# A change to a kernel

A Trainium2 kernel in raw Bass. Each change is traced through the code before it is run; then its result is given, and at the end why.

## The inputs

From the reference program:

~~~python
D_MODEL = 1024
BATCH = 1
SEQ = 512
DEPTH = 1
HEAD_DIM = 64
SWA_Q_HEADS = 8
SWA_KV_HEADS = 2
SWA_WINDOW = 128
FOX_HEADS = 8
BLOCK = 128
ROPE_THETA = 10000.0
N_EXPERTS = 32
TOP_K = 4
D_FF_EXPERT = D_MODEL
SWIGLU_LIMIT = 7.0
SWIGLU_ALPHA = 1.702
EPS = 1e-6
NEG = -1e30
ATTN_SCALE = HEAD_DIM ** -0.5
SWA_Q_W = SWA_Q_HEADS * HEAD_DIM
SWA_KV_W = SWA_KV_HEADS * HEAD_DIM
FOX_W = FOX_HEADS * HEAD_DIM
IN_SPLITS = (SWA_Q_W, SWA_KV_W, SWA_KV_W, FOX_W, FOX_W, FOX_W, FOX_HEADS, 2 * D_MODEL)
IN_W = SWA_Q_W + 2 * SWA_KV_W + 3 * FOX_W + FOX_HEADS + 2 * D_MODEL
kernel_name = "hybrid_swa_sink_fox_moe_block"
_drawn_inputs = setup_inputs
def setup_inputs(seed: int = 0) -> dict:
    key = jax.random.key(seed)
    ks = jax.random.split(key, 24)
    f32 = jnp.float32
    def nrm(k, shape, scale):
        return jax.random.normal(k, shape, f32) * scale
    L = DEPTH
    return {
        "x": nrm(ks[0], (BATCH, SEQ, D_MODEL), 1.0),
        "positions": (jnp.arange(SEQ, dtype=jnp.int32)[None, :]
                      + jax.random.randint(ks[1], (BATCH, 1), 0, 4096, dtype=jnp.int32)),
        "norm1_g": 1.0 + nrm(ks[2], (L, D_MODEL), 0.02),
        "w_in": nrm(ks[3], (L, D_MODEL, IN_W), D_MODEL ** -0.5),
        "b_forget": 3.0 + nrm(ks[4], (L, FOX_HEADS), 0.5),
        "b_gate": nrm(ks[5], (L, 2 * D_MODEL), 0.02),
        "q_norm_swa": 1.0 + nrm(ks[6], (L, HEAD_DIM), 0.02),
        "k_norm_swa": 1.0 + nrm(ks[7], (L, HEAD_DIM), 0.02),
        "sinks": nrm(ks[8], (L, SWA_Q_HEADS), 0.5),
        "q_norm_fox": 1.0 + nrm(ks[9], (L, HEAD_DIM), 0.02),
        "k_norm_fox": 1.0 + nrm(ks[10], (L, HEAD_DIM), 0.02),
        "w_o_swa": nrm(ks[11], (L, SWA_Q_W, D_MODEL), SWA_Q_W ** -0.5),
        "w_o_fox": nrm(ks[12], (L, FOX_W, D_MODEL), FOX_W ** -0.5),
        "w_out": nrm(ks[13], (L, D_MODEL, D_MODEL), D_MODEL ** -0.5),
        "norm2_g": 1.0 + nrm(ks[14], (L, D_MODEL), 0.02),
        "w_router": nrm(ks[15], (L, D_MODEL, N_EXPERTS), D_MODEL ** -0.5),
        "b_router": nrm(ks[16], (L, N_EXPERTS), 0.01),
        "w_gate_up": nrm(ks[17], (L, N_EXPERTS, D_MODEL, 2 * D_FF_EXPERT), D_MODEL ** -0.5),
        "b_gate_up": nrm(ks[18], (L, N_EXPERTS, 2 * D_FF_EXPERT), 0.01),
        "w_down": nrm(ks[19], (L, N_EXPERTS, D_FF_EXPERT, D_MODEL), D_FF_EXPERT ** -0.5),
        "b_down": nrm(ks[20], (L, N_EXPERTS, D_MODEL), 0.01),
    }
def setup_inputs(seed=0):
    import zlib
    import numpy as np
    out = dict(_drawn_inputs(seed))
    spreads = {}
    factors = {'b_gate': 4.408,
     'q_norm_swa': 3.457,
     'k_norm_swa': 3.969,
     'sinks': 31.057,
     'k_norm_fox': 3.563,
     'b_gate_up': 8.0,
     'b_down': 8.0}
    for name, (base, spread) in spreads.items():
        noise = np.random.default_rng([zlib.crc32(name.encode()), seed]).standard_normal(out[name].shape)
        drawn = base * np.exp(spread * noise) if base else spread * noise
        out[name] = __import__('jax').numpy.asarray(drawn.astype(out[name].dtype))
    for name, factor in factors.items():
        out[name] = (out[name] * factor).astype(out[name].dtype)
    return out
~~~

## The kernel

This version passes the check below. Parts that the changes do not touch are left out, as marked.

~~~python
from contextlib import ExitStack
import numpy as np
import concourse.bass as bass
from concourse import mybir
F32 = mybir.dt.float32
F32R = mybir.dt.float32r
BF16 = mybir.dt.bfloat16
I32 = mybir.dt.int32
ALU = mybir.AluOpType
ACT = mybir.ActivationFunctionType
AX = mybir.AxisListType
P = 128
HD = 64
ROPE_THETA = 10000.0
TOP_K = 4
LIMIT = 7.0
ALPHA = 1.702
EPS = 1e-6
NEG = -1e30
SCALE = HD ** -0.5
GW = 256
GROUP = 32
N_GROUPS = 3
SLOTS = GROUP * N_GROUPS
MAGIC = 12582912.0
TWO_PI = 2.0 * np.pi
# ... lines 27 to 29 left out
def bc(ap, axis, n):
    new = ap.unsqueeze(axis)
    shape = list(new.shape)
    shape[axis] = n
    return new.broadcast_to(shape)
def hybrid_block(nc, x, positions, norm1_g, w_in, b_forget, b_gate, q_norm_swa, k_norm_swa, sinks,
                 q_norm_fox, k_norm_fox, w_o_swa, w_o_fox, w_out, norm2_g, w_router, b_router,
                 w_gate_up, b_gate_up, w_down, b_down, out):
    T, D = x.shape[1:]
    NB, KD = T // P, D // P
    HF = b_forget.shape[1]
    HQ = sinks.shape[1]
    QW, FW = HQ * HD, HF * HD
    KV = (w_in.shape[2] - QW - 3 * FW - HF - 2 * D) // (2 * HD)
    KVW = KV * HD
    QKV = QW + 2 * KVW + 3 * FW
    E, F = w_gate_up.shape[1], w_down.shape[2]
    F2 = 2 * F
    assert (NB, KD, HQ, HF, KV, E, F, QKV) == (4, 8, 8, 8, 2, 32, 1024, 2304)
    KA, VA, QF = QW, QW + KVW, QW + 2 * KVW
    KF, VF = QF + FW, QF + 2 * FW
    FL, GATE = QKV, QKV + HF
    SWA_H, FOX_H = HQ + KV, 2 * HF
    N_QKV, N_GATE, N_O, N_OUT = QKV // GW, 2 * D // GW, D // GW, D // GW
    G_GATE, G_O = N_QKV, N_QKV + N_GATE
    G_OUT = G_O + N_O
    G_END = G_OUT + N_OUT
    SMALL, N_SMALL = 2 * GROUP, E // 2
    MAX_EXTRA = T * TOP_K // SMALL - 1
    LEVELS = -(-T // SMALL) - 1
    ITEMS = 2 * E + 2
    PAIRS = E // 2 - 1
    MAX_PAIRS = PAIRS + -(-MAX_EXTRA // 2)
    stage_waits = []
    total = [0, 0]
    for g in range(G_END):
        total[g % 2] += 32 if G_O <= g < G_OUT else 16
        stage_waits.append(total[g % 2])
    with ExitStack() as ctx:
# ... lines 69 to 71 left out
            def __init__(self, size):
                self.start, self.end = Region.top, Region.top + size
                self.at = self.start
                Region.top = self.end
                assert self.end <= nc.sbuf_usable_end, (self.end, nc.sbuf_usable_end)
            def rewind(self, offset=0):
                self.at = self.start + offset
            def put(self, name, shape, dt=F32):
                size = int(np.prod(shape[1:])) * (2 if dt == BF16 else 4)
                t = nc.alloc_sbuf_tensor_at(name, shape, dt, offset=self.at)
                self.at += (size + 31) // 32 * 32
                assert self.at <= self.end, (name, self.at - self.end)
                return t
        K = 1024
        stage, hold = Region(48 * K), Region(48 * K)
        xreg, r1, r2, work, const = Region(16 * K), Region(32 * K), Region(36 * K), Region(10 * K), Region(17 * K)
        st_w = stage.put("st_w", [P, 2, KD, GW])
        st_h = stage.put("st_h", [P, 2, KD, GW], F32R)
        st_l = stage.put("st_l", [P, 2, KD, GW], F32R)
        stage.rewind(16 * K)
        qa_lo = stage.put("qa_lo", [P, HQ // 2, T])
        stage.rewind(32 * K)
        qa_hi = stage.put("qa_hi", [P, HQ // 2, T])
        stage.rewind()
        gu_tail = stage.put("gu_tail", [P, 2, F2])
        wdn = stage.put("wdn", [P, 4, 2, D])
        gates_T = hold.put("gates_T", [P, 2 * KD, T])
        o_tok = hold.put("o_tok", [P, NB, QW + FW])
        hold.rewind()
        gu_head = hold.put("gu_head", [P, 6, F2])
        hold.rewind()
        hn_tok = hold.put("hn_tok", [P, NB, D])
        bgu_rows = hold.put("bgu_rows", [E, F2])
        vec_rows = hold.put("vec_rows", [32, P])
        wfl = hold.put("wfl", [P, KD, 32])
        wfl_hl = hold.put("wfl_hl", [P, KD, 64], F32R)
        flT = hold.put("flT", [64, T])
        assert hold.at <= hold.start + 32 * K
        hold.rewind(32 * K)
# ... lines 111 to 114 left out
        hT_h = r1.put("hT_h", [P, KD, T], F32R)
        hT_l = r1.put("hT_l", [P, KD, T], F32R)
# ... lines 117 to 126 left out
        tok = r2.put("tok", [P, NB, QKV])
# ... lines 128 to 166 left out
        HN = SWA_H + FOX_H
# ... lines 168 to 261 left out
        ps = ctx.enter_context(nc.psum_tensor("ps", [P, 8, 512], F32))
# ... lines 263 to 267 left out
        h2_dram = nc.dram_tensor("h2_dram", (T, D), F32, kind="Internal").ap()
# ... lines 269 to 271 left out
        w_in_v = w_in[0].rearrange("(k p) n -> p k n", p=P)
# ... lines 273 to 277 left out
        def sem(name):
            return ctx.enter_context(nc.semaphore(name))
# ... lines 280 to 288 left out
        hT_ps, hT_hi, hT_ready = sem("hT_ps"), sem("hT_hi"), sem("hT_ready")
        rows_ps, vcol_ready, bgu_ready = sem("rows_ps"), sem("vcol_ready"), sem("bgu_ready")
        split_hi, split_lo = sem("split_hi"), sem("split_lo")
        group_done, group_out = sem("group_done"), sem("group_out")
        wfl_hi, wfl_ready, fl_ps = sem("wfl_hi"), sem("wfl_ready"), sem("fl_ps")
        flT_ps, flT_ready = sem("flT_ps"), sem("flT_ready")
# ... lines 295 to 329 left out
        def groups(i):
            return N_GROUPS - i % 2
        def groups_before(i):
            return 3 * i - i // 2
        def lists_before(i):
            return 2 * i - i // 2
        def bigs_before(i):
            return i - i // 2
        def counted(per_pair, at, pair):
            return at if pair is None else pair * per_pair + at
        def gu_chunk(k):
            return gu_head[:, k, :] if k < 6 else gu_tail[:, k - 6, :]
        units = [(c, b, h) for c in range(NB) for b in (0, 1) for h in range(8)]
        NU = len(units)
        QKT = [(s, j) for s in range(4) for j in range((HQ // 2, KV, HF // 2, HF // 2)[s])]
        QKT_BANK = (4, 5, 2, 3)
        def wide_q(fox, h):
            return qf_wide[:, h] if fox else (qa_lo, qa_hi)[h // 4][:, h % 4]
        def turned(s, j):
            bank = ps[:, QKT_BANK[QKT.index((s, j)) % 4], :]
            if s % 2:
                return [((None, kaT, None, kfT)[s][:, j, :], bank, 1.0 if s < 2 else g_fx[:, 1:2])]
            out = []
            for a in (0, 1):
                rows = slice(a * HD, (a + 1) * HD)
                out.append((wide_q(s == 2, 2 * j + a)[rows, :], bank[rows, :], 1.0 if s < 2 else g_fx[rows, 0:1]))
            return out
        def width(n):
            c, fox, _ = units[n]
            return (c + 1) * P if fox else min(c + 1, 2) * P
        block = ctx.enter_context(nc.Block())
        @block.sync
        def _(sp):
            for c in range(NB):
                sp.dma_start(x_tok[:, c, :], x_v[:, c, :]).then_inc(x_in[c], 16)
            for g in range(G_END):
                if g >= 2:
                    sp.wait_ge(split_lo, g - 1)
                dst, s = st_w[:, g % 2], stage_in[g % 2]
                if g < G_O:
                    c0 = g * GW if g < G_GATE else GATE + (g - G_GATE) * GW
                    sp.dma_start(dst, w_in_v[:, :, c0:c0 + GW]).then_inc(s, 16)
                elif g < G_OUT:
                    c0 = (g - G_O) * GW
                    sp.dma_start(dst[:, 0:4], w_oa_v[:, :, c0:c0 + GW]).then_inc(s, 16)
                    sp.dma_start(dst[:, 4:8], w_ob_v[:, :, c0:c0 + GW]).then_inc(s, 16)
                else:
                    c0 = (g - G_OUT) * GW
                    sp.dma_start(dst, w_out_v[:, :, c0:c0 + GW]).then_inc(s, 16)
                if g == 0:
                    sp.dma_start(wfl[:, :, 0:HF], w_in_v[:, :, FL:FL + HF]).then_inc(wfl_in, 16)
                if g == 1:
                    sp.dma_start(bf_bc[:, :], b_forget[0].partition_broadcast(P)).then_inc(small_in, 16)
# ... lines 383 to 393 left out
            def load_gu(e, k):
                src = w_gu_v[e, k] if isinstance(e, int) else w_gu_v[bass.ds(e, 1), k].rearrange("a p n -> (a p) n")
                sp.dma_start(gu_chunk(k), src).then_inc(gu_in[k], 16)
            def load_dn(e, j):
                src = w_dn_v[e, j] if isinstance(e, int) else w_dn_v[bass.ds(e, 1), j].rearrange("a p k n -> (a p) k n")
                sp.dma_start(wdn[:, j, :, :], src).then_inc(dn_in[j], 16)
            sp.wait_ge(m_sum, KD)
            for k in range(6):
                load_gu(0, k)
            sp.wait_ge(split_lo, G_END)
            for k in range(6, KD):
                load_gu(0, k)
            sp.wait_ge(group_done, G_END)
            for j in (0, 1):
                load_dn(0, j)
# ... lines 409 to 418 left out
            def gu_free(k, i, pair=None):
                if k < KD - 1:
                    sp.wait_ge(gu_used[k], counted(2, i, pair))
                else:
                    sp.wait_ge(bank_done, counted(5, groups_before(i), pair))
# ... lines 424 to 443 left out
        def _(pool):
            steps = [0]
            def then(ins):
                steps[0] += 1
                ins.then_inc(pool_step, 1)
                pool.wait_ge(pool_step, steps[0])
# ... lines 450 to 495 left out
            for c in range(NB):
                pool.wait_ge(hs_var, c + 1)
                g.tensor_tensor(hs_r[:, c, :], hs_sum[:, c, :], minus_half[:, c, :], ALU.pow).then_inc(hs_rstd, 1)
            pool.wait_ge(group_done, G_O)
            for half in (0, 1):
                other = slice((1 - half) * HD, (2 - half) * HD)
                for part in (qa_lo, qa_hi):
                    g.memset(part[other, half::2, :], 0.0).then_inc(q_zeroed, 1)
            for half in (0, 1):
                other = slice((1 - half) * HD, (2 - half) * HD)
                g.memset(qf_wide[other, half::2, :], 0.0).then_inc(q_zeroed, 1)
            pool.wait_ge(group_done, G_END)
            g.iota(slot_i[:, 0, :], pattern=[[GROUP, 2], [0, 2], [1, GROUP]], base=0, channel_multiplier=0)
            then(g.iota(slot_i[:, 1, :], pattern=[[0, 4], [1, GROUP]], base=2 * GROUP, channel_multiplier=0))
# ... lines 510 to 512 left out
            def gather(small):
                g.indirect_dma_start(out=xg_a[:, :], out_offset=None, in_=h2_rows[:, :],
                                     in_offset=bass.IndirectOffsetOnAxis(ap=idx_g[:, 0:1], axis=0)).then_inc(xg_in, 16)
                if not small:
                    g.indirect_dma_start(out=xg_b[:, :], out_offset=None, in_=h2_rows[:, :],
                                         in_offset=bass.IndirectOffsetOnAxis(ap=idx_g[0:HD, 1:2], axis=0)).then_inc(xg_in, 16)
# ... lines 519 to 563 left out
        def _(act):
# ... lines 565 to 573 left out
            def split_high(g):
                act.wait_ge(stage_in[g % 2], stage_waits[g])
                if g >= 2:
                    act.wait_ge(group_done, g - 1)
                sc.copy(st_h[:, g % 2], st_w[:, g % 2]).then_inc(split_hi, 1)
            split_high(0)
            act.wait_ge(wfl_in, 16)
            act.wait_ge(consts, 1)
            sc.copy(wfl_hl[:, :, 0:32], wfl[:, :, :]).then_inc(wfl_hi, 1)
            act.wait_ge(vcol_ready, 1)
            for k in range(KD):
                act.wait_ge(hT_ps, k + 1)
                sc.activation(hT_h[:, k, :], ps[:, k % 4, :], ACT.Identity,
                              scale=vcol[:, k:k + 1]).then_inc(hT_hi, 1)
            split_high(1)
            for g in range(G_GATE):
                if g >= 1:
                    split_high(g + 1)
                act.wait_ge(group_done, g + 1)
                sc.copy(tok[:, :, g * GW:(g + 1) * GW],
                        ps[:, g % 2 * 2:g % 2 * 2 + 2, :].rearrange("p b (c n) -> p (b c) n", c=2)).then_inc(group_out, 1)
            for g in range(G_GATE, G_O):
                c = g - G_GATE
                split_high(g + 1)
                if g == G_O - 1:
                    act.wait_ge(c_ps, 1)
                    sc.activation(c_hi[:, :], ps[:, 7, :], ACT.Copy, scale=-1.0 / SCALE)
                    for r in (0, 64):
                        ins = sc.activation(c_rows[r:r + 32, :], ps[r:r + 32, 7, :], ACT.Copy, scale=-1.0 / SCALE)
                    ins.then_inc(c_hi_ready, 1)
                if c < NB:
                    act.wait_ge(group_out, G_GATE)
                    if c >= 1:
                        act.wait_ge(sq_read, c)
                    sc.activation(sq[:, 0:SWA_H * HD], tok[:, c, 0:SWA_H * HD], ACT.Square)
                    sc.activation(sq[:, SWA_H * HD:], tok[:, c, QF:QF + FOX_H * HD], ACT.Square).then_inc(heads_sq, 1)
                if c == 0:
                    act.wait_ge(ang_ready, 1)
                    sc.activation(sin_t[:, :, :], ang[:, :, :], ACT.Sin)
                    sc.activation(cos_t[:, :, :], ang[:, :, :], ACT.Sin, scale=0.5).then_inc(sin_ready, 1)
                if c == 4:
                    act.wait_ge(fl_abs, 1)
                    sc.activation(fl_a[:, :, :], fl_a[:, :, :], ACT.Exp, scale=-1.0).then_inc(fl_exp, 1)
                    act.wait_ge(fl_exp, 1)
                    sc.activation(fl_a[:, :, :], fl_a[:, :, :], ACT.Ln, bias=1.0).then_inc(fl_ln, 1)
                act.wait_ge(group_done, g + 1)
                for d in (0, 1):
                    j = 2 * c + d
                    ins = sc.activation(gates_T[:, j, :], ps[:, g % 2 * 2 + d, :], ACT.Sigmoid,
                                        bias=vcol[:, 16 + j:17 + j])
                ins.then_inc(group_out, 1)
            sc.activation(snk[:, :], zeros[:, 0:HQ], ACT.Exp)
            for n in range(1, len(QKT), 2):
# ... lines 627 to 631 left out
            for n in range(NU):
# ... lines 633 to 638 left out
                if n % 16 == 9:
                    act.wait_ge(snk_in, n // 16 + 1)
                    sc.activation(snk[:, :], snk[:, :], ACT.Exp).then_inc(snk_exp, 1)
            for k in range(KD):
                act.wait_ge(oT_ps, k + 1)
                sc.copy(oT_h[:, k, :], ps[:, k, :]).then_inc(oT_hi, 1)
            split_high(G_O + 1)
            for g in range(G_O, G_OUT):
                if g > G_O:
                    split_high(g + 1)
                for j in (2 * (g - G_O), 2 * (g - G_O) + 1):
                    act.wait_ge(m_sum, j + 1)
                    sc.copy(mT_h[:, j, :], merge_s[:, j % 2, :]).then_inc(m_hi, 1)
            def keep_odd(k):
                act.wait_ge(h2T_ps, k + 1)
                sc.activation(h2T[:, k, :], ps[:, 5, :], ACT.Identity,
                              scale=vcol[:, 8 + k:9 + k]).then_inc(h2T_out[1], 1)
# ... lines 656 to 667 left out
            for c in range(NB):
                sc.activation(h2n[:, c, :], x_tok[:, c, :], ACT.Identity, scale=rstd[:, 1, c:c + 1]).then_inc(h2_ready, 1)
                if c == 1:
                    act.wait_ge(r_shifted, 1)
                    sc.activation(r_ex[:, :, :], r_ex[:, :, :], ACT.Exp).then_inc(r_exp, 1)
            act.wait_ge(gateT_ps, 1)
            sc.copy(gateT[:, :], ps[:, 5, 0:P]).then_inc(gateT_ready, 1)
            def keep_rows(i, pair=None):
                if i > 0:
                    act.wait_ge(gu_turned, counted(5, groups_before(i), pair))
                for n in range(groups(i)):
                    act.wait_ge(bank_done, counted(5, groups_before(i) + n + 1, pair))
                    sc.copy(gu_tok[:, n, :], ps[:, n, :]).then_inc(rows_kept, 1)
            def sigmoid(i, pair=None):
                s = slice(0, groups(i) * GROUP)
                act.wait_ge(g_ready, counted(2, i + 1, pair))
                if i > 0:
                    act.wait_ge(gs_ready, counted(2, i, pair))
                sc.activation(act_s[:, :, s], act_g[:, :, s], ACT.Sigmoid, scale=ALPHA).then_inc(sig_ready, 1)
            def weigh(i, pair=None):
                col = slice(i, i + 1) if pair is None else bass.ds(pair * 2 + i, 1)
                act.wait_ge(consts, 1)
                act.wait_ge(dn_used[3], counted(2, i + 1, pair))
                act.wait_ge(y_free, counted(2, i + 1, pair))
                if i % 2 == 0:
                    sc.activation(y_odd[:, :], ps[HD:P, 5, :], ACT.Identity,
                                  scale=gate_all[HD:P, col, 1:2].rearrange("p a n -> p (a n)")).then_inc(y_odd_ready, 1)
                sc.activation(y_a[:, :], ps[:, 4, :], ACT.Identity,
                              scale=gate_all[:, col, 0:1].rearrange("p a n -> p (a n)")).then_inc(ya_ready, 1)
# ... lines 697 to 714 left out
        def _(dve):
            v = nc.vector
            steps = [0]
            def then(ins):
                steps[0] += 1
                ins.then_inc(dve_step, 1)
                dve.wait_ge(dve_step, steps[0])
            def split_low(g):
                dve.wait_ge(split_hi, g + 1)
                v.tensor_tensor(st_l[:, g % 2], st_w[:, g % 2], st_h[:, g % 2].bitcast(F32),
                                ALU.subtract).then_inc(split_lo, 1)
            dve.wait_ge(squared, NB)
            v.tensor_scalar(ssq[:, 0, :], ssq[:, 0, :], 1.0 / D, EPS, ALU.mult, ALU.add).then_inc(var_ready, 1)
# ... lines 728 to 734 left out
            for k in range(KD):
                dve.wait_ge(hT_hi, k + 1)
                v.scalar_tensor_tensor(out=hT_l[:, k, :], in0=ps[:, k % 4, :], scalar=vcol[:, k:k + 1],
                                       in1=hT_h[:, k, :].bitcast(F32), op0=ALU.mult,
                                       op1=ALU.subtract).then_inc(hT_ready, 1)
            split_low(1)
            dve.wait_ge(wfl_hi, 1)
# ... lines 742 to 744 left out
            v.tensor_copy(bgu[:, :, :].rearrange("p e j -> p j e"),
                          ps[:, 7, :].rearrange("p (j e) -> p j e", e=E)).then_inc(bgu_ready, 1)
            dve.wait_ge(consts, 1)
            v.tensor_reduce(eyes[:, :], ident[:, :].rearrange("p (a e) -> p e a", e=E), AX.X, ALU.add)
# ... lines 749 to 770 left out
            then(v.tensor_tensor(ang[:, :, :], bc(pos_f[:, :], 2, HD // 2), bc(inv[:, :], 1, NB), ALU.mult))
            then(v.tensor_scalar(ang_k[:, :, :], ang[:, :, :], float(1.0 / TWO_PI), MAGIC, ALU.mult, ALU.add))
            then(v.tensor_scalar(ang_k[:, :, :], ang_k[:, :, :], -MAGIC, None, ALU.add))
            for part in (C1, C2, C3):
                then(v.scalar_tensor_tensor(out=ang[:, :, :], in0=ang_k[:, :, :], scalar=-part, in1=ang[:, :, :],
                                            op0=ALU.mult, op1=ALU.add))
            v.tensor_scalar(ang[:, :, :], ang[:, :, :], 3.1415925, -3.1415925, ALU.min, ALU.max).then_inc(ang_ready, 1)
            v.tensor_scalar(sink8[:, :], sink_bc[:, :], 1.0 / SCALE, None, ALU.mult)
            for g in range(2, G_GATE + 1):
                split_low(g)
                if g == G_GATE:
                    dve.wait_ge(flT_ps, 1)
                    v.tensor_copy(flT[:, :], ps[0:64, 6, :]).then_inc(flT_ready, 1)
            dve.wait_ge(fl_ps, 1)
            then(v.tensor_tensor(fl[:, :, :], ps[:, 6, 0:NB * HF].rearrange("p (c h) -> p c h", c=NB),
                                 bc(bf_bc[:, :], 1, NB), ALU.add))
            v.scalar_tensor_tensor(out=fl_a[:, :, :], in0=fl[:, :, :], scalar=-1.0, in1=fl[:, :, :],
                                   op0=ALU.mult, op1=ALU.max).then_inc(fl_abs, 1)
            heads_a = [tok[:, c, 0:SWA_H * HD].rearrange("p (h d) -> p h d", d=HD) for c in range(NB)]
            heads_f = [tok[:, c, QF:QF + FOX_H * HD].rearrange("p (h d) -> p h d", d=HD) for c in range(NB)]
            for g in range(G_GATE, G_O):
                c = g - G_GATE
                split_low(g + 1)
                if c < NB:
                    dve.wait_ge(heads_sq, c + 1)
# ... lines 796 to 845 left out
            def finish_block(u):
                c, b = u // 2, u % 2
                dve.wait_ge(probs, 8 * u + 8)
                sums = den[:, 8 * u:8 * u + 8]
                if b == 0:
                    dve.wait_ge(snk_exp, c + 1)
                    then(v.tensor_tensor(sums, sums, snk[:, :], ALU.add))
                then(v.reciprocal(rden[:, 8 * u:8 * u + 8], sums))
                dve.wait_ge(pv_done, 8 * u + 8)
                v.tensor_tensor(o_tok[:, c, b * QW:(b + 1) * QW].rearrange("p (h d) -> p h d", d=HD),
                                ps[:, 6 + b, :].rearrange("p (h d) -> p h d", d=HD),
                                bc(rden[:, 8 * u:8 * u + 8], 2, HD), ALU.mult).then_inc(o_out, 1)
# ... lines 858 to 884 left out
            def merge_low(j):
                dve.wait_ge(m_hi, j + 1)
                v.tensor_tensor(mT_l[:, j, :], merge_s[:, j % 2, :], mT_h[:, j, :].bitcast(F32),
                                ALU.subtract).then_inc(m_ready, 1)
            for g in range(G_O, G_OUT):
                if g > G_O:
                    split_low(g + 1)
                for d in (0, 1):
                    if d == 0:
                        dve.wait_ge(half_done, g - G_O + 1)
                    else:
                        dve.wait_ge(group_done, g + 1)
                    j, bank = 2 * (g - G_O) + d, (g - G_O) % 2 * 4 + 2 * d
                    if j >= 1:
# ... lines 899 to 908 left out
            def keep_even(k):
                dve.wait_ge(h2T_ps, k + 1)
                v.tensor_scalar(h2T[:, k, :], ps[:, 4, :], vcol[:, 8 + k:9 + k], None, ALU.mult).then_inc(h2T_out[0], 1)
            for m in range(N_OUT):
                if m + 1 < N_OUT:
                    split_low(G_OUT + m + 1)
                dve.wait_ge(group_done, G_OUT + m + 1)
                s, b0 = slice(m * GW, (m + 1) * GW), m % 2 * 2
                v.tensor_tensor(x_tok[:, :, s], x_tok[:, :, s],
                                ps[:, b0:b0 + 2, :].rearrange("p b (c n) -> p (b c) n", c=2), ALU.add).then_inc(x1_ready, 1)
                if m >= 1:
                    keep_even(2 * m - 2)
# ... lines 921 to 962 left out
            def item(i, pair):
                return slice(i, i + 1) if pair is None else bass.ds(pair * 2 + i, 1)
            def choose(i, e, pair=None):
                n = 1 if i % 2 else 2
                for c in range(NB):
                    ins = v.tensor_scalar(sel[:, c, 0:n], slot_of[:, 0:n, :], first_place[:, item(i, pair)],
                                          slot_tab[:, c, e], ALU.add, ALU.is_equal)
                ins.then_inc(sel_ready, 1)
            def pick(i, e, pair=None):
                dve.wait_ge(list_ps, counted(2, i, pair))
                v.tensor_copy(row_now[:, :, :], row_tab[:, :, bass.ds(e, 1), :].rearrange("p c a t -> p c (a t)"))
                choose(i, bass.ds(e, 1), pair)
            def keep_gates(i, pair=None):
                n = 1 if i % 2 else 2
                own_gates = gate_all[:, item(i, pair), 0:n].rearrange("p a n -> p (a n)")
                then_gates(v.tensor_reduce(own_gates, list_v[:, 0:n, 2:5], AX.X, ALU.add), i, 1, pair)
                then_gates(v.scalar_tensor_tensor(out=own_gates, in0=place_of[:, 0:n], scalar=low_place[:, item(i, pair)],
                                                  in1=own_gates, op0=ALU.is_ge, op1=ALU.mult), i, 2, pair)
                v.scalar_tensor_tensor(out=own_gates, in0=place_of[:, 0:n], scalar=end_place[:, item(i, pair)],
                                       in1=own_gates, op0=ALU.is_lt, op1=ALU.mult)
            def then_gates(ins, i, step, pair):
                ins.then_inc(gates_step, 1)
                dve.wait_ge(gates_step, counted(4, 2 * i + step, pair))
            def index(i, pair=None):
                n = 1 if i % 2 else 2
                dve.wait_ge(list_ps, counted(2, i + 1, pair))
                if i > 0:
                    dve.wait_ge(xg_in, counted(48, 16 * lists_before(i), pair))
                v.tensor_reduce(row_f[:, 0:n], list_v[:, 0:n, 0:2], AX.X, ALU.add).then_inc(row_sum, 1)
                dve.wait_ge(row_sum, counted(2, i + 1, pair))
                v.tensor_scalar(idx_g[:, 0:n], row_f[:, 0:n], in_row[:, :], None, ALU.add)
                v.tensor_scalar(idx_all[:, item(i, pair), 0:n].rearrange("p a n -> p (a n)"), row_f[:, 0:n], in_row[:, :], None,
                                ALU.add).then_inc(idx_ready, 1)
            def move_rows(i, pair=None):
                dve.wait_ge(xT_ps, counted(2, i + 1, pair))
                ins = v.tensor_tensor(xT[:, :, 0:2 * GROUP], xT_a, bc(vcol[:, 8:8 + KD], 2, 2 * GROUP), ALU.mult)
                if i % 2 == 0:
                    ins = v.tensor_tensor(xT[:, :, 2 * GROUP:], xT_b, bc(vcol[:, 8:8 + KD], 2, GROUP), ALU.mult)
                ins.then_inc(xT_ready, 1)
            def activate(i, e, pair=None):
# ... lines 1003 to 1013 left out
                dve.wait_ge(gu_out, counted(2, i + 1, pair))
                v.tensor_scalar(act_g[:, :, rows], act_g[:, :, rows], LIMIT, None, ALU.min).then_inc(g_ready, 1)
                v.tensor_scalar(act_u[:, :, rows], act_u[:, :, rows], LIMIT, -LIMIT, ALU.min, ALU.max).then_inc(u_ready, 1)
                dve.wait_ge(sig_ready, counted(2, i + 1, pair))
                v.tensor_tensor(act_g[:, :, rows], act_g[:, :, rows], act_s[:, :, rows], ALU.mult).then_inc(gs_ready, 1)
                dve.wait_ge(gs_ready, counted(2, i + 1, pair))
                dve.wait_ge(u_ready, counted(2, i + 1, pair))
# ... lines 1021 to 1024 left out
            def weigh_odd(i, pair=None):
                col = slice(i, i + 1) if pair is None else bass.ds(pair * 2 + i, 1)
                dve.wait_ge(y_odd_ready, counted(1, bigs_before(i) + 1, pair))
                v.scalar_tensor_tensor(out=y_b[:, :], in0=ps[0:HD, 5, :],
                                       scalar=gate_all[0:HD, col, 1:2].rearrange("p a n -> p (a n)"),
                                       in1=y_odd[:, :], op0=ALU.mult, op1=ALU.add).then_inc(yb_ready, 1)
            def add_bias(c):
                for m in (2 * c, 2 * c + 1):
                    n0 = m % 2 * 512
                    dve.wait_ge(bdn_ps, m + 1)
                    v.tensor_tensor(x_tok[:, c, n0:n0 + 512], x_tok[:, c, n0:n0 + 512], ps[:, 4 + m % 2, :],
                                    ALU.add).then_inc(bdn_out, 1)
# ... lines 1037 to 1128 left out
        def _(pe):
# ... lines 1130 to 1135 left out
            for k in range(KD):
                if k >= 4:
                    pe.wait_ge(hT_ready, k - 3)
                for c in range(NB):
                    if k == 0:
                        pe.wait_ge(hn_ready, c + 1)
                    ins = pe.transpose(ps[:, k % 4, c * P:(c + 1) * P], hn_tok[:, c, k * P:(k + 1) * P], ident[:, :])
                ins.then_inc(hT_ps, 1)
            def rows_times_group(dst, xh, xl, wh, wl, waits):
                n = xh.shape[1]
                for k in range(n):
                    if waits:
                        pe.wait_ge(m_ready, k + 1)
                    pe.matmul(dst, xh[:, k], wh[:, k], start=(k == 0), stop=False)
                    pe.matmul(dst, xh[:, k], wl[:, k], start=False, stop=False)
                    ins = pe.matmul(dst, xl[:, k], wh[:, k], start=False, stop=(k == n - 1))
                return ins
            def group_times_rows(dst, wh, wl, xh, xl):
                n = wh.shape[1]
                for k in range(n):
                    pe.matmul(dst, wh[:, k], xh[:, k], start=(k == 0), stop=False)
                    pe.matmul(dst, wh[:, k], xl[:, k], start=False, stop=False)
                    ins = pe.matmul(dst, wl[:, k], xh[:, k], start=False, stop=(k == n - 1))
                return ins
            def token_group(bank, buffer, xh, xl, waits=False):
                for c in range(NB):
                    dst = ps[:, bank + c // 2, c % 2 * GW:(c % 2 + 1) * GW]
                    s = slice(c * P, (c + 1) * P)
                    ins = rows_times_group(dst, xh[:, :, s], xl[:, :, s], st_h[:, buffer], st_l[:, buffer],
                                           waits and c == 0)
                ins.then_inc(group_done, 1)
            pe.wait_ge(hT_ready, KD)
            for g in (0, 1):
                pe.wait_ge(split_lo, g + 1)
                token_group(2 * g, g, hT_h, hT_l)
            with pe.Fori(0, G_GATE // 2 - 1) as pair:
                for b in (0, 1):
                    pe.wait_ge(split_lo, pair * 2 + (b + 3))
                    pe.wait_ge(group_out, pair * 2 + (b + 1))
                    token_group(2 * b, b, hT_h, hT_l)
            pe.wait_ge(wfl_ready, 1)
            pe.wait_ge(vcol_ready, 1)
            for k in range(KD):
                pe.matmul(ps[0:64, 6, :], wfl_hl[:, k, :], hT_h[:, k, :], start=(k == 0), stop=False)
                ins = pe.matmul(ps[0:64, 6, :], wfl_hl[:, k, :], hT_l[:, k, :], start=False, stop=(k == KD - 1))
            ins.then_inc(flT_ps, 1)
            pe.wait_ge(split_lo, G_GATE)
            pe.wait_ge(group_out, G_GATE - 2)
            token_group(0, 0, hT_h, hT_l)
            pe.wait_ge(flT_ready, 1)
            for c in range(NB):
                ins = pe.matmul(ps[:, 6, c * HF:(c + 1) * HF], flT[:, c * P:(c + 1) * P], c_pick[0:64, :],
                                start=True, stop=True)
            ins.then_inc(fl_ps, 1)
            def gate_group(b):
                for d in (0, 1):
                    s = slice(d * P, (d + 1) * P)
                    ins = group_times_rows(ps[:, 2 * b + d, :], st_h[:, b, :, s], st_l[:, b, :, s], hT_h, hT_l)
                ins.then_inc(group_done, 1)
            with pe.Fori(0, N_GATE // 2 - 1) as pair:
                for b in (0, 1):
                    pe.wait_ge(split_lo, pair * 2 + (G_GATE + b + 1))
                    pe.wait_ge(group_out, pair * 2 + (G_GATE + b - 1))
                    gate_group((G_GATE + b) % 2)
            pe.wait_ge(split_lo, G_O - 1)
            pe.wait_ge(group_out, G_O - 3)
            gate_group((G_O - 2) % 2)
            pe.wait_ge(lf_ready, 1)
            pe.wait_ge(bgu_ready, 1)
            for c in range(NB):
                ins = pe.matmul(ps[:, 7, c * P:T], lf[:, c, :], upto[:, 0:T - c * P], start=(c == 0), stop=(c == NB - 1))
            ins.then_inc(c_ps, 1)
            pe.wait_ge(split_lo, G_O)
            pe.wait_ge(group_out, G_O - 2)
            gate_group((G_O - 1) % 2)
            pe.wait_ge(qk_ready, NB)
            pe.wait_ge(group_out, G_O - 1)
            for n, (s, j) in enumerate(QKT):
                if n >= 4:
                    pe.wait_ge(qkT_out[n % 2], n // 2 - 1)
                for c in range(NB):
                    c0 = (0, None, QF, KF)[s]
                    src = k_dup[:, c, j].rearrange("p a d -> p (a d)") if s == 1 else tok[:, c, c0 + j * P:c0 + (j + 1) * P]
                    ins = pe.transpose(ps[:, QKT_BANK[n % 4], c * P:(c + 1) * P], src, ident[:, :])
                ins.then_inc(qkT_ps, 1)
            def unit_scores(n):
                c, fox, h = units[n]
                w, bank = width(n), n % 4
                if n >= 4:
                    pe.wait_ge(probs, n - 3)
                q = wide_q(fox, h)[:, c * P:(c + 1) * P]
                k0 = (c + 1) * P - w
                kv = kfT[:, h // 2, k0:k0 + w] if fox else kaT[:, h // (HQ // KV), k0:k0 + w]
                pe.matmul(ps[:, bank, 0:w], q, kv, start=True, stop=False)
                if fox:
# ... lines 1231 to 1237 left out
            def unit_transposes(n):
                pe.wait_ge(probs, n + 1)
                if n >= 2:
                    pe.wait_ge(pT_ready, n - 1)
                for kb in range(width(n) // P):
                    ins = pe.transpose(ps[:, 4 + n % 2, kb * P:(kb + 1) * P], p_sb[:, n % 3, kb * P:(kb + 1) * P], ident[:, :])
                ins.then_inc(pT_ps, 1)
            def unit_values(n):
                c, fox, h = units[n]
                u, nk = n // 8, width(n) // P
                pe.wait_ge(pT_ready, n + 1)
                if n % 8 == 0 and u >= 2:
                    pe.wait_ge(o_out, u - 1)
                v0 = VF + h * HD if fox else VA + h // (HQ // KV) * HD
                for kb in range(nk):
                    ins = pe.matmul(ps[:, 6 + fox, h * HD:(h + 1) * HD], pT_sb[:, n % 2, kb * P:(kb + 1) * P],
                                    tok[:, c + 1 - nk + kb, v0:v0 + HD], start=(kb == 0), stop=(kb == nk - 1))
                ins.then_inc(pv_done, 1)
            pe.wait_ge(c_ready, 1)
            pe.wait_ge(q_zeroed, 6)
            pe.wait_ge(group_out, G_O)
            pe.wait_ge(qkT_out[0], (len(QKT) + 1) // 2)
            pe.wait_ge(qkT_out[1], len(QKT) // 2)
            for n in range(NU + 3):
                if n < NU:
                    unit_scores(n)
                if 2 <= n < NU + 2:
                    unit_transposes(n - 2)
                if n >= 3:
                    unit_values(n - 3)
            for k in range(KD):
                if k % 4 == 0:
                    pe.wait_ge(o_out, 2 * NB - 1 + k // 4)
# ... lines 1271 to 1273 left out
            for g in range(G_O, G_OUT):
                pe.wait_ge(split_lo, g + 1)
                if g >= G_O + 2:
                    pe.wait_ge(m_sum, 2 * (g - G_O - 1))
                for d in (0, 1):
                    s = slice(d * P, (d + 1) * P)
                    for branch in (0, 1):
# ... lines 1281 to 1283 left out
                        ins = group_times_rows(ps[:, (g - G_O) % 2 * 4 + 2 * d + branch, :], st_h[:, g % 2, kk, s],
                                               st_l[:, g % 2, kk, s], oT_h[:, kk], oT_l[:, kk])
                    ins.then_inc(group_done if d else half_done, 1)
            def turn_x1(m):
                pe.wait_ge(x1_ready, m + 1)
                for k in (2 * m, 2 * m + 1):
                    if k >= 2:
                        pe.wait_ge(h2T_out[k % 2], k // 2)
                    for c in range(NB):
                        ins = pe.transpose(ps[:, 4 + k % 2, c * P:(c + 1) * P], x_tok[:, c, k * P:(k + 1) * P], ident[:, :])
                    ins.then_inc(h2T_ps, 1)
            def route(m):
                for half in (0, 1):
                    pe.wait_ge(h2T_out[half], m + 1)
                if m % 2 == 0:
                    return
                for k in range(2 * m - 2, 2 * m + 2):
                    rows = slice(k % 4 * E, (k % 4 + 1) * E)
                    ins = pe.matmul(ps[rows, 6, :], w_rt[:, k, :], h2T[:, k, :], start=(m == 1), stop=(m == N_OUT - 1))
                if m == N_OUT - 1:
                    ins.then_inc(lgT_ps, 1)
            for g in range(G_OUT, G_END):
                pe.wait_ge(split_lo, g + 1)
                if g >= G_OUT + 2:
                    pe.wait_ge(x1_ready, g - G_OUT - 1)
                token_group((g - G_OUT) % 2 * 2, g % 2, mT_h, mT_l, waits=(g == G_OUT))
                if g > G_OUT:
                    turn_x1(g - 1 - G_OUT)
# ... lines 1312 to 1339 left out
            def lists(i, pair=None):
                pe.wait_ge(sel_ready, counted(2, i + 1, pair))
                if i > 0:
                    pe.wait_ge(idx_ready, counted(2, i, pair))
                for a in (0,) if i % 2 else (0, 1):
                    for c in range(NB):
                        ins = pe.matmul(list_v[:, a, :], sel[:, c, a, :], row_now[:, c, :], start=(c == 0), stop=(c == NB - 1))
                ins.then_inc(list_ps, 1)
            def turn_rows(i, pair=None):
                pe.wait_ge(xg_in, counted(48, 16 * lists_before(i + 1), pair))
                if i > 0:
                    pe.wait_ge(xT_ready, counted(2, i, pair))
                by_half_a = ps[:, 6, :].rearrange("p (h c g s) -> p c g h s", h=2, c=4, g=2)
                by_half_b = ps[:, 7, 0:256].rearrange("p (h c s) -> p c h s", h=2, c=4)
                for c in range(4):
                    ins = pe.transpose(by_half_a[:, c], xg_a[:, c * P:(c + 1) * P], ident[:, :])
                if i % 2 == 0:
                    for c in range(4):
                        ins = pe.transpose(by_half_b[:, c], xg_b[:, c * P:(c + 1) * P], ident[0:HD, 0:HD])
                ins.then_inc(xT_ps, 1)
            def bias_rows(c):
                pe.wait_ge(gateT_ready, 1)
                pe.wait_ge(b_dn_in, 16 * NB)
                for m in (2 * c, 2 * c + 1):
                    if m >= 2:
                        pe.wait_ge(bdn_out, m - 1)
                    pe.matmul(ps[:, 4 + m % 2, :], gateT[c * E:(c + 1) * E, :],
                              b_dn[c * E:(c + 1) * E, m % 2 * 512:(m % 2 + 1) * 512], start=True, stop=True).then_inc(bdn_ps, 1)
# ... lines 1368 to 1387 left out
            def extras():
                pe.wait_ge(extra_ready, 1)
                pe.wait_ge(gates_step, 3)
                for a, col in enumerate((x_expert, x_first, x_low)):
                    ins = pe.matmul(extra_ps[:, a, :], col[:, :].broadcast_to([E, P]), eyes[0:E, :], start=True, stop=True)
                ins.then_inc(extra_ps_done, 1)
            def turn_gate_up(i, pair=None):
                for n in range(groups(i)):
                    pe.wait_ge(rows_kept, counted(5, groups_before(i) + n + 1, pair))
                    out_v = ps[:, n, :].rearrange("p (j c s) -> p c j s", j=4, c=4)
                    for c in range(4):
                        ins = pe.transpose(out_v[:, c], gu_tok[:, n, c * P:(c + 1) * P], ident[:, :])
                    ins.then_inc(gu_turned, 1)
# ... lines 1401 to 1452 left out
_INS = ["x", "positions", "norm1_g", "w_in", "b_forget", "b_gate", "q_norm_swa", "k_norm_swa", "sinks",
        "q_norm_fox", "k_norm_fox", "w_o_swa", "w_o_fox", "w_out", "norm2_g", "w_router", "b_router",
        "w_gate_up", "b_gate_up", "w_down", "b_down"]
def kernel(**inputs):
# ... lines 1457 to 1461 left out
    for name in _INS:
        a = _np.ascontiguousarray(inputs[name])
        arrays[f"in_{name}_dram"] = a
        args.append(nc.dram_tensor(f"in_{name}_dram", a.shape, mybir.dt.from_np(a.dtype), kind="ExternalInput").ap())
    args.append(nc.dram_tensor("out_0_dram", inputs["x"].shape, F32, kind="ExternalOutput").ap())
# ... lines 1467 to 1470 left out
~~~

## The check

Each version is built for the chip and then run in the instruction-level simulator with its race detector on. The run must end, and the outputs must be finite and agree with the reference within bounds. A version can fail by a data race, a semaphore race, a deadlock, NaN or inf, wrong values, a read of memory that it has not written, or a refusal by the build. The simulator fills memory that was never written with NaN and refuses most reads of bytes that still belong to an earlier tile. The race detector takes semaphore waits and drains, with what follows from them, as order. Queue order serves between TensorE's matmuls and transposes, except in the row-tile case below; on another engine it does not order a compute instruction's write after an earlier compute instruction's read, whatever the distance. It also counts as data races, when nothing orders them, two engines on one PSUM bank and 32-partition quadrant, reads included; two matmuls from different row tiles of one tiling mode into one bank and quadrant; and two Pool instructions in which different Q7 cores both read or both write the same 16 partitions, the cores being counted from each operand's start partition. A wait on an engine's compute instruction covers its earlier compute instructions. Most reads of SBUF or PSUM bytes last written under another tensor's name are refused, padding included.

## Change 1, to the kernel above

~~~diff
--- before.py
+++ after.py
@@ -51,6 +51,9 @@
     FL, GATE = QKV, QKV + HF
     SWA_H, FOX_H = HQ + KV, 2 * HF
     N_QKV, N_GATE, N_O, N_OUT = QKV // GW, 2 * D // GW, D // GW, D // GW
+    N_WIDE = N_QKV // 2
+    QKV_OUT = N_WIDE + N_QKV % 2
+    KH = KD // 2
     G_GATE, G_O = N_QKV, N_QKV + N_GATE
     G_OUT = G_O + N_O
     G_END = G_OUT + N_OUT
@@ -88,6 +91,9 @@
         st_w = stage.put("st_w", [P, 2, KD, GW])
         st_h = stage.put("st_h", [P, 2, KD, GW], F32R)
         st_l = stage.put("st_l", [P, 2, KD, GW], F32R)
+        st_w_wide = [st_w[:, b].rearrange("p (k a) n -> p k (a n)", a=2) for b in (0, 1)]
+        st_h_wide = [st_h[:, b].rearrange("p (k a) n -> p k (a n)", a=2) for b in (0, 1)]
+        st_l_wide = [st_l[:, b].rearrange("p (k a) n -> p k (a n)", a=2) for b in (0, 1)]
         stage.rewind(16 * K)
         qa_lo = stage.put("qa_lo", [P, HQ // 2, T])
         stage.rewind(32 * K)
@@ -366,7 +372,10 @@
                 if g >= 2:
                     sp.wait_ge(split_lo, g - 1)
                 dst, s = st_w[:, g % 2], stage_in[g % 2]
-                if g < G_O:
+                if g < 2 * N_WIDE:
+                    c0 = g // 2 * 2 * GW
+                    sp.dma_start(st_w_wide[g % 2], w_in_v[:, g % 2 * KH:(g % 2 + 1) * KH, c0:c0 + 2 * GW]).then_inc(s, 16)
+                elif g < G_O:
                     c0 = g * GW if g < G_GATE else GATE + (g - G_GATE) * GW
                     sp.dma_start(dst, w_in_v[:, :, c0:c0 + GW]).then_inc(s, 16)
                 elif g < G_OUT:
@@ -589,9 +598,14 @@
             for g in range(G_GATE):
                 if g >= 1:
                     split_high(g + 1)
-                act.wait_ge(group_done, g + 1)
-                sc.copy(tok[:, :, g * GW:(g + 1) * GW],
-                        ps[:, g % 2 * 2:g % 2 * 2 + 2, :].rearrange("p b (c n) -> p (b c) n", c=2)).then_inc(group_out, 1)
+                if g >= 2 * N_WIDE:
+                    act.wait_ge(group_done, g + 1)
+                    sc.copy(tok[:, :, g * GW:(g + 1) * GW],
+                            ps[:, 0:2, :].rearrange("p b (c n) -> p (b c) n", c=2)).then_inc(group_out, 1)
+                elif g % 2:
+                    act.wait_ge(group_done, g + 1)
+                    b0 = g // 2 % 2 * NB
+                    sc.copy(tok[:, :, (g - 1) * GW:(g + 1) * GW], ps[:, b0:b0 + NB, :]).then_inc(group_out, 1)
             for g in range(G_GATE, G_O):
                 c = g - G_GATE
                 split_high(g + 1)
@@ -602,7 +616,7 @@
                         ins = sc.activation(c_rows[r:r + 32, :], ps[r:r + 32, 7, :], ACT.Copy, scale=-1.0 / SCALE)
                     ins.then_inc(c_hi_ready, 1)
                 if c < NB:
-                    act.wait_ge(group_out, G_GATE)
+                    act.wait_ge(group_out, QKV_OUT)
                     if c >= 1:
                         act.wait_ge(sq_read, c)
                     sc.activation(sq[:, 0:SWA_H * HD], tok[:, c, 0:SWA_H * HD], ACT.Square)
@@ -780,7 +794,7 @@
                 split_low(g)
                 if g == G_GATE:
                     dve.wait_ge(flT_ps, 1)
-                    v.tensor_copy(flT[:, :], ps[0:64, 6, :]).then_inc(flT_ready, 1)
+                    v.tensor_copy(flT[:, :], ps[0:64, 2, :]).then_inc(flT_ready, 1)
             dve.wait_ge(fl_ps, 1)
             then(v.tensor_tensor(fl[:, :, :], ps[:, 6, 0:NB * HF].rearrange("p (c h) -> p c h", c=NB),
                                  bc(bf_bc[:, :], 1, NB), ALU.add))
@@ -1164,25 +1178,37 @@
                     ins = rows_times_group(dst, xh[:, :, s], xl[:, :, s], st_h[:, buffer], st_l[:, buffer],
                                            waits and c == 0)
                 ins.then_inc(group_done, 1)
-            pe.wait_ge(hT_ready, KD)
-            for g in (0, 1):
-                pe.wait_ge(split_lo, g + 1)
-                token_group(2 * g, g, hT_h, hT_l)
-            with pe.Fori(0, G_GATE // 2 - 1) as pair:
-                for b in (0, 1):
-                    pe.wait_ge(split_lo, pair * 2 + (b + 3))
-                    pe.wait_ge(group_out, pair * 2 + (b + 1))
-                    token_group(2 * b, b, hT_h, hT_l)
+            def wide_half(w, half):
+                k0 = half * KH
+                for c in range(NB):
+                    dst, rows = ps[:, w % 2 * NB + c, :], slice(c * P, (c + 1) * P)
+                    for k in range(KH):
+                        if w == 0 and c == 0:
+                            pe.wait_ge(hT_ready, k0 + k + 1)
+                        pe.matmul(dst, hT_h[:, k0 + k, rows], st_h_wide[half][:, k], start=(half == 0 and k == 0), stop=False)
+                        pe.matmul(dst, hT_h[:, k0 + k, rows], st_l_wide[half][:, k], start=False, stop=False)
+                        ins = pe.matmul(dst, hT_l[:, k0 + k, rows], st_h_wide[half][:, k], start=False,
+                                        stop=(half == 1 and k == KH - 1))
+                ins.then_inc(group_done, 1)
+            for w in range(N_WIDE):
+                if w == 1:
+                    pe.wait_ge(bgu_ready, 1)
+                if w >= 2:
+                    pe.wait_ge(group_out, w - 1)
+                for half in (0, 1):
+                    pe.wait_ge(split_lo, 2 * w + half + 1)
+                    wide_half(w, half)
             pe.wait_ge(wfl_ready, 1)
             pe.wait_ge(vcol_ready, 1)
+            pe.wait_ge(group_out, N_WIDE - 1)
             for k in range(KD):
-                pe.matmul(ps[0:64, 6, :], wfl_hl[:, k, :], hT_h[:, k, :], start=(k == 0), stop=False)
-                ins = pe.matmul(ps[0:64, 6, :], wfl_hl[:, k, :], hT_l[:, k, :], start=False, stop=(k == KD - 1))
+                pe.matmul(ps[0:64, 2, :], wfl_hl[:, k, :], hT_h[:, k, :], start=(k == 0), stop=False)
+                ins = pe.matmul(ps[0:64, 2, :], wfl_hl[:, k, :], hT_l[:, k, :], start=False, stop=(k == KD - 1))
             ins.then_inc(flT_ps, 1)
             pe.wait_ge(split_lo, G_GATE)
-            pe.wait_ge(group_out, G_GATE - 2)
             token_group(0, 0, hT_h, hT_l)
             pe.wait_ge(flT_ready, 1)
+            pe.wait_ge(group_out, N_WIDE)
             for c in range(NB):
                 ins = pe.matmul(ps[:, 6, c * HF:(c + 1) * HF], flT[:, c * P:(c + 1) * P], c_pick[0:64, :],
                                 start=True, stop=True)
@@ -1195,10 +1221,10 @@
             with pe.Fori(0, N_GATE // 2 - 1) as pair:
                 for b in (0, 1):
                     pe.wait_ge(split_lo, pair * 2 + (G_GATE + b + 1))
-                    pe.wait_ge(group_out, pair * 2 + (G_GATE + b - 1))
+                    pe.wait_ge(group_out, pair * 2 + (QKV_OUT + b - 1))
                     gate_group((G_GATE + b) % 2)
             pe.wait_ge(split_lo, G_O - 1)
-            pe.wait_ge(group_out, G_O - 3)
+            pe.wait_ge(group_out, QKV_OUT + N_GATE - 3)
             gate_group((G_O - 2) % 2)
             pe.wait_ge(lf_ready, 1)
             pe.wait_ge(bgu_ready, 1)
@@ -1206,10 +1232,10 @@
                 ins = pe.matmul(ps[:, 7, c * P:T], lf[:, c, :], upto[:, 0:T - c * P], start=(c == 0), stop=(c == NB - 1))
             ins.then_inc(c_ps, 1)
             pe.wait_ge(split_lo, G_O)
-            pe.wait_ge(group_out, G_O - 2)
+            pe.wait_ge(group_out, QKV_OUT + N_GATE - 2)
             gate_group((G_O - 1) % 2)
             pe.wait_ge(qk_ready, NB)
-            pe.wait_ge(group_out, G_O - 1)
+            pe.wait_ge(group_out, QKV_OUT + N_GATE - 1)
             for n, (s, j) in enumerate(QKT):
                 if n >= 4:
                     pe.wait_ge(qkT_out[n % 2], n // 2 - 1)
@@ -1255,7 +1281,7 @@
                 ins.then_inc(pv_done, 1)
             pe.wait_ge(c_ready, 1)
             pe.wait_ge(q_zeroed, 6)
-            pe.wait_ge(group_out, G_O)
+            pe.wait_ge(group_out, QKV_OUT + N_GATE)
             pe.wait_ge(qkT_out[0], (len(QKT) + 1) // 2)
             pe.wait_ge(qkT_out[1], len(QKT) // 2)
             for n in range(NU + 3):
~~~

### Trace

1. The diff in order.
 - Constants: QKV=2304, GW=256, N_QKV=9, N_GATE=8, so G_GATE=9, G_O=17; new N_WIDE=4, QKV_OUT=5, KH=4.
 - `st_*_wide`: views of each stage buffer as [P, 4, 512].
 - SP: stages 0 to 7 load half of the k rows for 512 columns.
 - ACT: one copy into `tok` per wide group (4) plus one for g=8; `group_out` ends the phase at 5; the `Square` wait becomes QKV_OUT.
 - DVE: the `flT` copy reads bank 2 instead of 6.
 - PE: `pe.wait_ge(hT_ready, KD)`, the two first token groups and the Fori go; `wide_half` comes in on banks `w % 2 * NB + c`, with waits on `hT_ready`, `bgu_ready`, `group_out`, `split_lo`.
 - PE: the forget-gate matmuls go to bank 2; extra `group_out` waits; the gate-phase waits on `group_out` are renumbered.

2. Views and loads. `st_w[:, b]` is [P, 8, 256]; pairs of k merge into 512 adjacent columns, so [P, 4, 512] is contiguous. For g=0 the DMA reads k 0..3, columns 0..511; g=1 reads k 4..7 of the same columns; g=7 reads k 4..7, columns 1536..2047. Shapes match, and each stage still adds one 16 to `stage_in[g % 2]`, as `stage_waits` counts. g=8 takes `c0 = 2048`, columns 2048..2303. The split instructions run over the whole buffer and are indifferent to the view. Nothing new is allocated.

3. Matmul shapes. Output is 512 fp32 columns, one 2 KiB bank; moving operand [P, 512], stationary [P, 128], both F32R. Legal. `start` is true only at half 0, k 0; half 1 continues the accumulation in the same bank. Between the halves of one w no other matmul enters those banks, so the written bits stay. The sum covers all 8 k, three products each.

4. Stage buffer reuse. `split_high(2)` rewrites `st_h[0]` after `group_done` 1, which wide half (0,0) gives. `split_low(2)` follows `split_hi` 3, which follows that wait, so `st_l[0]` is free also. `split_high(8)` waits `group_done` 7, that is w=3 half 0. SP waits `split_lo` g-1 before reloading `st_w`. These hold.

5. Evacuation. g=1 (w=0): ACT waits `group_done` 2, reads banks 0..3, writes `tok` columns 0..511, `group_out`=1. g=3: `group_done` 4, banks 4..7. g=7: banks 4..7, columns 1536..2047, `group_out`=4. g=8: `group_done` 9, banks 0,1, `group_out`=5. Source [P, 4, 512] equals destination [P, NB, 512]. On PE, w=2 waits `group_out` 1 and w=3 waits 2: right for the banks they reuse.

6. Does the loop lock? PE half (0,1) needs `split_lo` 2; ACT reaches `split_high(1)` after the hT loop, which needs only `hT_ps`; DVE reaches `split_low(1)` after `hT_ready` 8. At g=1 ACT does `split_high(2)`, needing `group_done` 1, then waits 2. At g=8 it does `split_high(9)`, needing `group_done` 8, then waits 9; PE needs `split_lo` 9 and `flT_ready`, and DVE needs `split_hi` 10 and `flT_ps`. All are reachable. No cycle in the printed lines.

7. First wide group against the hT transposes: the removed block began with `pe.wait_ge(hT_ready, KD)`. What did that wait hold? It ordered the uses of k 0..7 of hT_h and hT_l, and it also ordered every read of banks 0..3 by ACT and DVE. The transposes write `ps[:, k % 4, ...]`, so k=4,5,6,7 leave their results in banks 0,1,2,3. The last wait inside that loop is at k=7: `pe.wait_ge(hT_ready, k - 3)`, value 4. That covers DVE's reads for k=0..3 only.

8. The new waits. On entering w=0, PE waits `split_lo` 1. `split_low(0)` stands in a left-out stretch, but `split_low(1)` comes directly after the hT loop and group 0 is split high before ACT's loop. Could `split_lo` 1 instead cover the loop? Only if `split_low(0)` came between the loop and `split_low(1)`, and the print shows those adjacent; so it precedes the loop and orders none of its reads. Then in `wide_half(0, 0)`, c=0, k=0: `pe.wait_ge(hT_ready, 1)`, already met, and `pe.matmul(ps[:, 0, :], ..., start=True)` overwrites bank 0.

9. Who still reads bank 0? For k=4, ACT runs `sc.activation(hT_h[:, 4, :], ps[:, 0, :], ...)` after `hT_ps` 5, and DVE runs `scalar_tensor_tensor(... in0=ps[:, 0, :] ...)` after `hT_hi` 5, raising `hT_ready` to 5. PE has seen only 4. The later c=0 waits are 1, 2, 3, 4, so nothing in half 0 ever asks for 5. Banks 1, 2, 3 (c=1..3) likewise are written with only 4 known, while k=5, 6, 7 are read from them by ACT and DVE. The waits for 5..8 come in half 1, after all four banks have been overwritten.

10. Does another path order this? PE's `hT_ready` 4 implies DVE's k=3 done and ACT's k=3 done, not k=4. Queue order on PE orders transposes before matmuls, but says nothing about the other engines' reads. The Trainium skill's PSUM page says two engines on one bank and quadrant at once raise a collision, reads included, and wants a semaphore guard by bank. There is none. This is a write after read with no order, and if the matmul lands first, hT for k=4 takes products instead of the transposed rows.

11. Remaining places. w=1 uses banks 4..7 after `bgu_ready` 1, which covers DVE's bank 7 read. The forget-gate matmuls in bank 2 wait `group_out` 3, so the w=2 copy has read it. The `fl` matmuls into bank 6 wait `group_out` 4, covering w=3. `token_group(0, 0)` uses banks 0,1 after the same 3. Gate group 9 uses banks 2,3: `group_out` 4 and the earlier `flT_ready` cover it. Group 10 waits 5, covering g=8. After the Fori (groups 9..14) group 15 waits 5+8-3=10 and group 16 waits 11; the QKT transposes wait 12, the units 13. Consistent.

12. Weighing. Loads, shapes, accumulation, semaphore counts and the later bank handovers close. The fault is in the first wide group: `hT_ready` is awaited only up to 4 before banks 0..3 are overwritten, while the k=4..7 reads by ACT and DVE of those banks are unordered. It holds on every schedule as missing order and is met before any output comparison. A wrong value or NaN would only be its consequence; the forecast is a data race on PSUM bank 0.

Verdict before the run: it fails with a data race (chance of passing: 4 in 100).

### Result

The version failed with a data race.

~~~text
PsumBankConflict: PSUM bank conflict (core 0): PE WRITE(ps) and the earlier Activation READ(ps) both use PSUM bank 0, partitions 0-31, and nothing orders them: the earlier instruction is Activation instruction #15 and engine PE is only synchronized with Activation instructions through #14.
Prior Instruction I-968 : ACT Activation wait:S[hT_ps]>=5 out=[dt.float32r@hT_h_69_set+2048:[[4096, 128], [1, 512]]] in=[dt.float32@ps_set:[[4096, 128], [1, 512]], 0, dt.float32@vcol_136_set+4:[[32, 128], [1, 1]], 0] func=ActivationFunctionType.Identity  update:S[hT_hi]++1
Current Instruction I-3099 :  PE Matmult wait:S[hT_ready]>=1 out=[dt.float32@ps_set:[[4096, 128], [1, 512]]] in=[dt.float32r@st_h_50_set:[[4096, 128], [1, 512]], dt.float32r@hT_h_69_set:[[4096, 128], [1, 128]]] start_tensor_calc=True stop_tensor_calc=False tile_size=(128, 128) tile_position=(0, 0) 
~~~

## Trying a fix

Step 9 found it: Activation #15 is the k=4 read of bank 0 at `hT_ps` 5, and the PE matmul waits only `hT_ready` 1. Bank c needs `hT_ready` c + 5 before its first write; staggering this keeps the early start the change wanted.

~~~diff
--- before.py
+++ after.py
@@ -1183,7 +1183,7 @@
                 for c in range(NB):
                     dst, rows = ps[:, w % 2 * NB + c, :], slice(c * P, (c + 1) * P)
+                    if w == 0 and half == 0:
+                        pe.wait_ge(hT_ready, NB + c + 1)
                     for k in range(KH):
-                        if w == 0 and c == 0:
-                            pe.wait_ge(hT_ready, k0 + k + 1)
                         pe.matmul(dst, hT_h[:, k0 + k, rows], st_h_wide[half][:, k], start=(half == 0 and k == 0), stop=False)
                         pe.matmul(dst, hT_h[:, k0 + k, rows], st_l_wide[half][:, k], start=False, stop=False)
~~~

The waits are 5, 6, 7, 8 for banks 0 to 3. Each value means that DVE has finished k = c + 4, and DVE had waited for ACT's `hT_hi` of the same k. The last value covers all of hT for half 1. ACT and DVE finish that loop without any wide group, so no cycle arises. The later handovers recount cleanly; the risk left is an unprinted wait on the renumbered `group_out`, or an unprinted reader of banks 4 to 6. Chance of passing: 88 in 100.

The patched version passed the check.

The run confirms that the staggered waits remove the race and that the renumbered `group_out` waits pass the check; it does not prove the order for a chip, where the patched version was not run. The patch cures the fault and keeps the wide groups. It gives up any matmul into bank 0 before `hT_ready` 5. The removed `pe.wait_ge(hT_ready, KD)`, put back before the loop over `w`, would also order these reads (not run), but it would hold the first matmul until `hT_ready` 8.

## Why change 1 failed

The rule is in the message and in the Trainium skill's PSUM page: accesses of two engines to one bank and quadrant need a semaphore between them, reads included. Before the change, `pe.wait_ge(hT_ready, KD)` gave that order for banks 0 to 3. The page gives a hardware error and wrong data for a collision, and a late read would take matmul sums as transposed rows, so a chip is exposed too (not run).

The trace in hindsight. Steps 7 to 9 decided it, and they hold. The message shows the wait at step 8 and the pair at step 9, and "through #14" bears out that PE's order ends before the k=4 read.

Step 8 placed `split_low(0)` although it stands in left-out lines. Its inference rests on the hT loop and `split_low(1)` being printed adjacent, and the message agrees: `split_lo` 1 brought no later Activation order.

Step 11 checked only bank 7 for w=1. What used banks 4 to 6 earlier is partly left out; the patched version still writes them at w=1 and passes, which settles it for the check only. The trace named no second fault, and the run of the patched version showed none.

To carry over. When one full wait on a counter is replaced by per-index waits, check that they still cover the remaining readers of every PSUM bank the consumer overwrites, besides the operands it reads.
